# Forward pass of a hybrid LRU, RWKV and gated feed-forward model

A Trainium2 kernel in Tile, and a series of changes to it. Each change is traced through the code, then its result is given.

Weights stream from DRAM into the 21 slots of tag `b4`, where `weights_split` turns each raw piece that the plan does not flag into a float32r high part and a remainder, and `mm3` forms three products per block on TensorE. By default `project_gen` accumulates four output blocks in four PSUM banks over four chunks of weights, calls `evac` on the last chunk and yields after every block of a chunk. `project` spends each yield by calling `background`, which advances queued generators such as `blocks()`, `gate_weights()` and `scale()` by whole steps, so the place where an instruction enters the program depends on these step counts. Dependencies between engines follow from that program order: a read waits for a write only if the write was issued before it. While `self.starting` is true, `pin` additionally keeps chosen instructions in program order.

## The inputs

The reference program's inputs, by name, type and shape:

~~~text
x: float32 [1, 512, 1024]
lru_norm: float32 [1, 1024]
lru_w_in: float32 [1, 1024, 2048]
lru_b_in: float32 [1, 2048]
lru_conv_w: float32 [1, 4, 1024]
lru_conv_b: float32 [1, 1024]
lru_gate_w: float32 [1, 2, 16, 64, 64]
lru_gate_b: float32 [1, 2, 16, 64]
lru_lambda: float32 [1, 1024]
lru_w_out: float32 [1, 1024, 1024]
lru_b_out: float32 [1, 1024]
rwkv_norm: float32 [1, 1024]
rwkv_mix: float32 [1, 6, 1024]
rwkv_w_rkv: float32 [1, 3, 1024, 1024]
rwkv_w0: float32 [1, 1024]
rwkv_w1: float32 [1, 1024, 64]
rwkv_w2: float32 [1, 64, 1024]
rwkv_a0: float32 [1, 1024]
rwkv_a1: float32 [1, 1024, 64]
rwkv_a2: float32 [1, 64, 1024]
rwkv_g1: float32 [1, 1024, 160]
rwkv_g2: float32 [1, 160, 1024]
rwkv_k_k: float32 [1, 1024]
rwkv_k_a: float32 [1, 1024]
rwkv_r_k: float32 [1, 16, 64]
rwkv_ln_w: float32 [1, 1024]
rwkv_ln_b: float32 [1, 1024]
rwkv_w_out: float32 [1, 1024, 1024]
ffn_norm: float32 [2, 1024]
ffn_w_up: float32 [2, 1024, 6144]
ffn_conv_w: float32 [2, 3, 3072]
ffn_conv_b: float32 [2, 3072]
ffn_w_down: float32 [2, 3072, 1024]
final_norm: float32 [1024]
~~~

## The kernel

This version passes the check below. Parts that the changes do not touch are left out, as marked.

~~~python
from contextlib import ExitStack
import concourse.bass as bass
import concourse.tile as tile
from concourse import mybir
from concourse.masks import make_identity
F32 = mybir.dt.float32
F32R = mybir.dt.float32r
AF = mybir.ActivationFunctionType
ALU = mybir.AluOpType
AX = mybir.AxisListType
PSUM = bass.MemoryType.PSUM
DRAM = bass.MemoryType.DRAM
NOSYNC = mybir.DependencyInfo(mybir.DependencyClass.NoSync, mybir.DependencyReason.DATA)
P = 128
D = 1024
T = 512
KB = D // P
DFF = 3072
FB = DFF // P
C = 64
NC = T // C
EPS = 1e-6
GN_EPS = 64e-5
DECAY_C = 0.6065306597126334
N4 = 21
WARM = 17
HALVES = (3, 5, 7, 9, 11)
PARAMS = [
    [("lru_b_in", 16), ("lru_conv_w", 32), ("lru_conv_b", 8),
     ("lru_gate_b", 16), ("lru_lambda", 8), ("lru_b_out", 8),
     ("rwkv_norm", 8), ("rwkv_w0", 8), ("rwkv_a0", 8), ("rwkv_k_k", 8), ("lru_norm", 8)],
    [("rwkv_mix", 48), ("rwkv_k_a", 8), ("rwkv_r_k", 8), ("rwkv_ln_w", 8),
     ("rwkv_ln_b", 8), ("ffn_norm", 16)],
    [("ffn_conv_w0", 72), ("ffn_conv_b0", 24)],
# ... lines 35 to 37 left out
    def full(name, lead, groups):
        for g in groups:
            for k in range(0, 8, 2):
                yield name, lead, k * P, g * 512, 2
# ... lines 42 to 59 left out
class Kernel:
    def __init__(self, ctx, tc, I, out):
        self.ctx, self.tc, self.nc, self.I, self.out = ctx, tc, tc.nc, I, out
    def mm3(self, ps, w, x, start, stop, more=False):
        wh, wl = w
        xh, xl = x
        mm = lambda *a, **kw: self.nc.tensor.matmul(ps, *a, skip_group_check=more, **kw)
        mm(wh, xh, start=start, stop=False)
        mm(wh, xl, start=False, stop=False)
        mm(wl, xh, start=False, stop=stop)
    def push(self, task, lane=0):
        self.tasks[lane].append(task)
    def background(self, n, lane=0):
        tasks = self.tasks[lane]
        self.due[lane] += n
        while self.due[lane] >= 1:
            self.due[lane] -= 1
            while tasks and next(tasks[0], None) is None:
                tasks.pop(0)
    def need(self, what):
        while what not in self.done:
            self.background(1)
    def drain(self):
        for lane, tasks in enumerate(self.tasks):
            while tasks:
                self.background(1, lane)
        self.due = [0, 0, 0]
    def bank(self, name="ps"):
        return self.psum.tile([P, 512], F32, tag="bank", name=name, bufs=8)
    def b4(self, dt, shape, name):
        return self.xsp.tile([P] + list(shape), dt, tag="b4", name=name, bufs=N4)
    def pair(self, name):
        t = self.b4(F32R, (2, T), name)
        return t[:, 0], t[:, 1]
    def split(self, src, hi, lo, dve=False, pin=False):
        put = (self.nc.vector.tensor_copy if dve else self.nc.scalar.copy)(hi, src)
        if pin:
            self.tc.keep_in_program_order(put)
        self.pin(put)
        self.pin(self.nc.vector.tensor_tensor(lo, src, hi.bitcast(F32), ALU.subtract))
    def pin(self, ins):
        return self.tc.keep_in_program_order(ins) if self.starting else ins
    def plan_weights(self):
        I = self.I
        plan = []
        self.quads = []
        index = {key: i for i, key in enumerate(pieces())}
        def piece(w, r0, c0, k):
            return I["weights"][index[w + (r0, c0, k)]].rearrange("p (k c) -> p k c", k=k)
        def add(w, r0, c0, k=2):
            plan.append((piece(w, r0, c0, k), k, False, None))
        def full(w, groups, rows=8):
            for g in groups:
                for k in range(0, rows, 2):
                    add(w, k * P, g * 512)
        def ffn(l):
            up, dn = ("ffn_w_up", (l,)), ("ffn_w_down", (l,))
            def gu(six):
                for n in range(2 * six, 2 * six + 2):
                    self.quads.append(len(plan))
                    a = lambda i, j: piece(up, j * 512, (1 - i) * DFF + n * 256, 4)
                    if n in HALVES:
                        for first, more in (((0, 0), None), ((1, 1), (1, 0)), ((0, 1), None), ((1, 0), (0, 0)), ((1, 1), None)):
                            plan.append((a(*first), 4, True, more and a(*more)))
                    else:
                        for i, j in ((1, 0), (0, 0), (1, 1), (0, 1)):
                            plan.append((a(i, j), 4, False, None))
                self.quads.append(len(plan))
            def dd(row, n):
                for g in range(2):
                    for k in range(0, n, 2):
                        add(dn, row + k * P, g * 512)
            gu(0)
            for six in range(1, 6):
                gu(six)
                if six < 5:
                    dd((six - 1) * 512, 4)
            dd(2048, 8)
        full(("lru_w_in", (0,)), [2, 3, 0, 1])
        full(("lru_w_out", (0,)), [0, 1])
        ffn(0)
        for i in (1, 0):
            full(("rwkv_w_rkv", (0, i)), [0, 1])
        for g in range(4):
            for k in range(0, 8, 4):
                add(("rwkv_w_rkv", (0, 2)), k * P, g * 256, 4)
        for h in range(2):
            for g in range(4):
                add(("rwkv_w_out", (0,)), h * 512, g * 256, 4)
        ffn(1)
        self.plan = plan
        self.loaded, self.splitted = {}, {}
        self.n_load = self.n_split = self.n_used = 0
    def weights_load(self, upto):
        while self.n_load < min(upto, len(self.plan)):
            i = self.n_load
            src, k, _, more = self.plan[i]
            raw = self.b4(F32, (k, D // k), f"raw{i}")
            if i:
                self.nc.sync.dma_start(raw, src)
            else:
                for j in range(k):
                    self.nc.sync.dma_start(raw[:, j], src[:, j])
                    if j == 0:
                        self.nc.sync.dma_start(self.pv[:, 0:P], self.I["params"][:, 0:P])
            if more is not None:
                self.nc.gpsimd.dma_start(raw, more, accum_op=ALU.add)
            self.loaded[i] = raw
            self.n_load += 1
    def weights_split(self, upto, pin=False, between=None):
        while self.n_split < min(upto, len(self.plan)):
            i = self.n_split
            if self.plan[i][2]:
                self.n_split += 1
                continue
            self.weights_load(i + 1)
            raw = self.loaded.pop(i)
            k = self.plan[i][1]
            hi = self.b4(F32R, (k, D // k), f"wh{i}")
            lo = self.b4(F32R, (k, D // k), f"wl{i}")
            for j in range(k) if i == 0 else [slice(0, k)]:
                self.split(raw[:, j], hi[:, j], lo[:, j], pin=pin)
                if j == 0:
                    between()
            self.splitted[i] = (hi, lo)
            self.n_split += 1
    def next_weights(self, ahead=2):
        while self.plan[self.n_used][2]:
            self.n_used += 1
        i = self.n_used
        self.weights_load(i + 3)
        self.weights_split(i + ahead)
        self.n_used += 1
        return self.splitted.pop(i)
    def project_gen(self, xs, evac, nob=4, kb=8, kc=2, join=2, early=None, x0=0, ahead=2):
        pss = [self.bank(f"acc{o}") for o in range(nob)]
        n = kb // kc
        for cs in [[c] for c in range(n - join)] + [list(range(max(n - join, 0), n))]:
            first = early and cs[0] == 0
            ws = [self.next_weights(1 if first else ahead) for _ in cs]
            if first:
                (wh, wl), = ws
                for o in range(nob):
                    self.mm3(pss[o], (wh[:, 0, o * P : (o + 1) * P], wl[:, 0, o * P : (o + 1) * P]), xs[0], True, False)
                early()
                self.weights_split(2, pin=True)
            for o in range(nob):
                for c, (wh, wl) in zip(cs, ws):
                    for k in range(1 if first else 0, kc):
                        kk = c * kc + k
                        self.mm3(pss[o], (wh[:, k, o * P : (o + 1) * P], wl[:, k, o * P : (o + 1) * P]),
                                 xs[x0 + kk], kk == 0, kk == kb - 1)
                        if k % 2:
                            if kk == kb - 1:
                                evac(o, pss[o])
                            last = o == nob - 1 and k == kc - 1 and c == cs[-1]
                            half = len(cs) == 2 and 2 * o + 2 == nob and k == kc - 1 and c == cs[-1]
                            yield c + 1 if last else c if half else 0
    def project(self, *args, after=None, rate=2, rate1=0, **kw):
        for c in self.project_gen(*args, **kw):
            self.background(rate)
            self.background(rate1, 1)
            if c and after:
                after(c - 1)
    def setup(self):
        self.tasks, self.due, self.done, self.starting = ([], [], []), [0, 0, 0], set(), True
        nc, tc, ctx = self.nc, self.tc, self.ctx
        self.const = ctx.enter_context(tc.tile_pool(name="const", bufs=1))
        self.psum = ctx.enter_context(tc.tile_pool(name="psum", bufs=1, space=PSUM))
        self.xsp = ctx.enter_context(tc.tile_pool(name="xsp", bufs=1))
        dram = ctx.enter_context(tc.tile_pool(name="dram", bufs=1, space=DRAM))
        self.xd = dram.tile([P, KB, T], F32, name="xd")
        self.tgd = dram.tile([160, T], F32, name="tgd")
        c = self.const
        self.x = c.tile([P, KB, T], F32, tag="x", name="x", bufs=1)
        c.tile([P, 24], F32, name="pad")
        self.ident = c.tile([P, P], F32, name="ident")
        make_identity(nc, self.ident)
        self.inv_d = c.tile([P, 1], F32, name="inv_d")
        nc.vector.memset(self.inv_d, 1.0 / D)
        self.mhalf = c.tile([P, 1], F32, name="mhalf")
        nc.scalar.mul(self.mhalf, self.inv_d, -0.5 * D)
        self.pv = c.tile([P, 4 * P], F32, name="pv")
        self.col = {}
        for g, group in enumerate(PARAMS):
            r = 0
            for name, n in group:
                self.col[name] = g * P + r
                r += n
    def params_rest(self):
        nc = self.nc
        self.om = self.const.tile([P, 48], F32, name="om")
        self.oka = self.const.tile([P, 8], F32, name="oka")
        self.nkk = self.const.tile([P, 8], F32, name="nkk")
        pin = self.tc.keep_in_program_order
        pin(nc.vector.tensor_scalar(self.om, self.vec("rwkv_mix", 0, 48), -1.0, 1.0, ALU.mult, ALU.add))
        pin(nc.vector.tensor_scalar(self.oka, self.vec("rwkv_k_a", 0, 8), -1.0, 1.0, ALU.mult, ALU.add))
        pin(nc.vector.tensor_scalar(self.nkk, self.vec("rwkv_k_k", 0, 8), -1.0, None, ALU.mult))
        yield 1
    def vec(self, name, i, n=1):
        c = self.col[name] + i
        return self.pv[:, c : c + n]
    def norm_begin(self):
        self.sqacc = self.xsp.tile([P, T], F32, tag="sq", name="sqacc", bufs=3)
    def scaled_block(self, cb, gain, room=None):
        nc = self.nc
        xb = self.x[:, cb, :]
        hi, lo = room or self.pair(f"xs{cb}")
        self.pin(nc.scalar.mul(hi, xb, gain))
        self.pin(nc.vector.scalar_tensor_tensor(lo, xb, gain, hi.bitcast(F32), ALU.mult, ALU.subtract))
        return hi, lo
    def norm_block(self, cb, gain, room=None):
        x = self.scaled_block(cb, gain, room)
        self.squares(cb)
        return x
    def squares(self, cb):
        nc, xb = self.nc, self.x[:, cb, :]
        if cb == 0:
            self.pin(nc.scalar.activation(self.sqacc, xb, AF.Square))
        else:
            sq = self.xsp.tile([P, T], F32, tag="sq", name="sq", bufs=3)
            self.pin(nc.scalar.activation(sq, xb, AF.Square))
            self.pin(nc.vector.tensor_tensor(self.sqacc, self.sqacc, sq, ALU.add))
    def norm_end(self, rbs):
        nc = self.nc
        ps = self.bank("ssq")
        for b in range(4):
            nc.tensor.matmul(ps[:, b : b + 1], self.sqacc[:, b * P : (b + 1) * P], self.inv_d, start=True, stop=True)
        ms = self.xsp.tile([P, 4], F32, tag="ms", name="ms", bufs=2)
        nc.vector.tensor_scalar(ms, ps[:, :4], EPS, None, ALU.add)
        yield from self.inverse_root(ms, rbs)
    def inverse_root(self, ms, rbs):
        nc = self.nc
        rs = self.rs = self.xsp.tile([P, 4], F32, tag="rs", name="rs", bufs=2)
        nc.gpsimd.tensor_tensor(rs, ms, self.mhalf.to_broadcast([P, 4]), ALU.pow)
        yield 1
        pb = self.bank("rbc")
        for b in range(4):
            nc.tensor.matmul(pb[:, b * P : (b + 1) * P], rs[:, b : b + 1].to_broadcast([P, P]), self.ident, start=True, stop=True)
        rb = self.xsp.tile([P, T], F32, tag="sq", name="rb", bufs=3)
        nc.scalar.copy(rb, pb)
        rbs.append(rb)
        yield 1
    def load_x(self):
        nc = self.nc
        xT = self.I["xT"]
        nc.scalar.dma_start(self.x[:, 0], xT[:, 0])
        self.weights_load(1)
        nc.sync.dma_start(self.x[:, 1], xT[:, 1])
        for i in range(1, 4):
            self.weights_load(i + 1)
            nc.sync.dma_start(self.x[:, 2 * i : 2 * i + 2], xT[:, 2 * i : 2 * i + 2])
        nc.sync.dma_start(self.pv[:, P:], self.I["params"][:, P:])
        ps = self.bank("warm")
        for i in range(WARM):
            nc.tensor.transpose(ps[:, i % 4 * P : i % 4 * P + P], self.ident, self.ident)
        self.norm_begin()
        xs = []
        def block(cb):
            xs.append(self.scaled_block(cb, self.vec("lru_norm", cb)))
        return xs, block
    def lru(self):
        nc, tc, I = self.nc, self.tc, self.I
        xs, block = self.load_x()
        with tc.tile_pool(name="lru", bufs=1) as pool:
            def t(tag, bufs, dt=F32, n=T):
                return pool.tile([P, n], dt, tag=tag, name=tag, bufs=bufs)
            self.weights_split(1, between=lambda: block(0))
            def blocks():
                for cb in range(2, KB):
                    block(cb)
                    self.squares(cb - 2)
                    yield 1
                for cb in range(KB - 2, KB):
                    self.squares(cb)
                    yield 1
            pool.tile([P, 56], F32, name="pad")
            gh = pool.tile([P, 8, P], F32R, name="gh")
            gl = pool.tile([P, 8, P], F32R, name="gl")
            nsp, sp, hsp, cb2, nb, gbi = (pool.tile([P, 8], F32, name=n) for n in ("nsp8", "sp8", "hsp8", "cb2", "nb", "gbi"))
            half = lambda e: slice(e * 64, e * 64 + 64)
            inorder = {}
            def behind(name, ins):
                if name in inorder:
                    tc.add_manual_dep(ins.ins, inorder[name].ins.name, NOSYNC, reason="tables")
                return ins
            def gate_weights():
                lam = self.vec("lru_lambda", 0, 8)
                y, s, s2 = (pool.tile([P, 8], F32, name=n) for n in ("spy", "sps", "sps2"))
                self.pin(nc.scalar.activation(y, lam, AF.Abs))
                nc.scalar.activation(y, y, AF.Exp, scale=-1.0)
                nc.vector.tensor_scalar(s, y, 2.0, None, ALU.add)
                nc.vector.reciprocal(s, s)
                nc.vector.tensor_tensor(s, s, y, ALU.mult)
                nc.vector.tensor_tensor(s2, s, s, ALU.mult)
                nc.vector.tensor_scalar(sp, s2, 1.0 / 17, None, ALU.mult)
                yield 1
                for j in range(7, 0, -1):
                    nc.vector.scalar_tensor_tensor(sp, sp, 1.0 / (2 * j + 1), s2, ALU.add, ALU.mult)
                nc.vector.tensor_scalar(sp, sp, 1.0, None, ALU.add)
                yield 1
                nc.vector.tensor_tensor(sp, sp, s, ALU.mult)
                nc.vector.tensor_scalar(sp, sp, 16.0, None, ALU.mult)
                nc.vector.tensor_scalar(s, lam, -8.0, 0.0, ALU.mult, ALU.max)
                nc.vector.tensor_tensor(sp, sp, s, ALU.add)
                nc.vector.tensor_scalar(nsp, sp, -1.0, None, ALU.mult)
                nc.vector.tensor_scalar(hsp, sp, 0.5, None, ALU.mult)
                bu = self.vec("lru_b_in", 8, 8)
                self.pin(nc.vector.tensor_tensor(cb2, self.vec("lru_conv_w", 0, 8), self.vec("lru_conv_w", 8, 8), ALU.add))
                for j in range(2, 4):
                    nc.vector.tensor_tensor(cb2, cb2, self.vec("lru_conv_w", 8 * j, 8), ALU.add)
                nc.vector.tensor_tensor(cb2, cb2, bu, ALU.mult)
                nc.vector.tensor_tensor(cb2, cb2, self.vec("lru_conv_b", 0, 8), ALU.add)
                self.pin(nc.vector.tensor_scalar(nb, bu, -1.0, None, ALU.mult))
                yield 1
                for e in range(2):
                    self.pin(nc.scalar.copy(gbi[half(1 - e)], self.vec("lru_gate_b", 8, 8)[half(e)]))
                yield from self.params_rest()
                graw = self.b4(F32, (8, P), "graw")
                nc.sync.dma_start(graw, I["gates"])
                yield 1
                yield 1
                self.split(graw, gh, gl)
                yield 1
            st, us, rbs = {}, {}, []
            def scale():
                root = self.norm_end(rbs)
                for step in (0, 1, 0, 0, 1):
                    if step:
                        next(root)
                    yield 1
            def first(c):
                if c == 1:
                    self.drain()
                    self.push(scale(), 1)
                    self.push(gate_weights())
                elif c == 2:
                    while not rbs:
                        self.background(1, 1)
                elif c == 3:
                    self.starting = False
            def take(b, ps):
                u = us[b] = t("u", 4, n=T + 3)
                nc.vector.tensor_copy(u[:, 0:3], nb[:, b : b + 1].to_broadcast([P, 3]))
                nc.vector.tensor_tensor(u[:, 3:], ps, rbs[0], ALU.mult)
            def gates(b):
                u = us.pop(b)
                xr = t("xr", 3)
                cw = lambda j: self.vec("lru_conv_w", j * 8 + b)
                nc.vector.tensor_scalar(xr, u[:, 0:T], cw(0), cb2[:, b : b + 1], ALU.mult, ALU.add)
                for j in range(1, 4):
                    nc.vector.scalar_tensor_tensor(xr, u[:, j : j + T], cw(j), xr, ALU.mult, ALU.add)
                yield 1
                xh, xl = t("xrs", 4, F32R), t("xrs", 4, F32R)
                self.split(xr, xh, xl)
                yield 1
                yield 1
                ps = [self.bank("pg") for _ in range(2)]
                for j, (w, x) in enumerate(((gh, xh), (gh, xl), (gl, xh))):
                    for e in range(2):
                        nc.tensor.matmul(ps[e], w[half(e), b, :], x[half(e)], start=j == 0, stop=j == 2, tile_position=(e * 64, 0))
                yield 1
                r, i, th = t("r", 6), t("i", 9), t("th", 6)
                for e in range(2):
                    h, o = half(e), half(1 - e)
                    behind("exp", nc.scalar.activation(r[h], ps[e][h], AF.Sigmoid, bias=self.vec("lru_gate_b", b)[h]))
                    behind("exp", nc.scalar.activation(i[h], ps[e][o], AF.Sigmoid, bias=gbi[o, b : b + 1]))
                yield 1
                inorder["th"] = behind("exp", nc.scalar.activation(th, r, AF.Tanh, scale=hsp[:, b : b + 1]))
                nc.vector.tensor_tensor(i, i, xr, ALU.mult)
                st[b] = (r, i, th)
                yield 1
            def recur(bs):
                for b in bs:
                    inorder["sqrt"] = behind("th", nc.scalar.activation(st[b][2], st[b][2], AF.Sqrt))
                    nc.vector.tensor_tensor(st[b][1], st[b][1], st[b][2], ALU.mult)
                    yield 1
                for b in bs:
                    r, i, th = st[b]
                    last = behind("sqrt", nc.scalar.activation(r, r, AF.Exp, scale=nsp[:, b : b + 1]))
                    nc.vector.scalar_tensor_tensor(i, r, 1.0, i, ALU.add, ALU.mult)
                    nc.vector.tensor_tensor_scan(i, r, i, 0.0, ALU.mult, ALU.add)
                    yield 1
                inorder["exp"] = last
            outs = {}
            yn = {}
            def branch(b, ps):
                yn[b] = t("yn", 4)
                nc.vector.tensor_tensor(yn[b], ps, rbs[0], ALU.mult)
            def gated(bs):
                for b in bs:
                    behind("exp", nc.scalar.activation(yn[b], yn[b], AF.Gelu_apprx_tanh, bias=self.vec("lru_b_in", b)))
                    yield 1
                for b in bs:
# ... lines 454 to 457 left out
                    else:
                        ox = pool.tile([P, 2, T], F32R, tag="out", name="out", bufs=4)
                        oh, ol = ox[:, 0], ox[:, 1]
                    self.split(hs, oh, ol)
                    outs[b] = (oh, ol)
                    yield 1
            self.push(blocks())
            for g in range(2):
                self.project(xs, lambda o, ps: take(g * 4 + o, ps), after=None if g else first, rate=1.2, rate1=0 if g else 1.2, join=2 if g else 1,
                             early=None if g else lambda: block(1))
                for b in (0, 1, 2, 3) if g == 0 else (4, 5):
                    self.push(gates(b))
            self.push(recur(range(4)))
            for b in (6, 7):
                self.push(gates(b))
            self.push(recur(range(4, 8)))
            for g in range(2):
                self.project(xs, lambda o, ps: branch(g * 4 + o, ps), rate=1.9)
                self.push(gated(range(g * 4, g * 4 + 4)))
            xs2 = {}
            self.norm_begin()
            def fin(b, ps):
                xb = self.x[:, b, :]
                nc.vector.scalar_tensor_tensor(xb, ps, self.vec("lru_b_out", b), xb, ALU.add, ALU.add)
                xs2[b] = self.norm_block(b, self.vec("ffn_norm", b))
            for g in range(2):
                self.project(outs, lambda o, ps: fin(g * 4 + o, ps), rate=1.7)
        return xs2
    def ffn(self, l, xs, finish, after=None):
        nc, tc = self.nc, self.tc
        last = l == 1
        with tc.tile_pool(name=f"ffn{l}", bufs=1) as pool:
            def t(tag, bufs, dt=F32, n=T):
                return pool.tile([P, n], dt, tag=tag, name=tag, bufs=bufs)
            rbs, norm = [], []
            gpads = [pool.tile([P, 2, T + 2], F32, name=f"gpad{i}") for i in range(2)]
            for u in gpads:
                nc.vector.memset(u[:, :, 0:2], 0.0)
            late = []
            xtok = None
            if last:
                xtok = pool.tile([P, 4, D], F32, name="xtok")
# ... lines 500 to 507 left out
            def start(c):
                if c == 0:
                    norm.append(self.norm_end(rbs))
                    next(norm[0])
                elif c == 1:
                    next(norm[0])
                    if last:
                        self.push(by_tokens())
            H = T // 2
            two = lambda ps: ps.rearrange("p (e t) -> p e t", e=2)
            sums = [pool.tile([P, 2, 4, H], F32R, tag="xt", name="xt", bufs=4) for _ in range(4)]
            gain = lambda b: self.vec("ffn_norm", l * 8 + b)
            def operands():
                n1, t2, t3, t4 = sums
                def parts(t, k, f):
                    nc.scalar.copy(t[:, 0, k], f)
                    nc.vector.tensor_tensor(t[:, 1, k], f, t[:, 0, k].bitcast(F32), ALU.subtract)
                stt = nc.vector.scalar_tensor_tensor
                minus = pool.tile([P, 4], F32, name="minus")
                nc.vector.tensor_scalar(minus, self.vec("ffn_norm", l * 8 + 4, 4), -1.0, None, ALU.mult)
                for k in range(4):
                    x1, x2 = self.x[:, k, :], self.x[:, 4 + k, :]
# ... lines 530 to 545 left out
            def hidden(n):
                if last and n // 2 % 2:
                    if n == 2:
                        self.drain()
                    if n % 2 == 0:
                        self.xhid = self.const.tile([P, 2, 2, 2, T], F32R, tag="x", name="hid", bufs=1)
                    return self.xhid[:, n % 2]
                if n == 0:
                    pool.tile([P, 16], F32, name="pad")
                return pool.tile([P, 2, 2, T], F32R, tag="hid", name="hid", bufs=2 if last else 4)
            rb = lambda u, v: rbs[0][:, u:v].unsqueeze(1).to_broadcast([P, 2, v - u])
            tt, stt = nc.vector.tensor_tensor, nc.vector.scalar_tensor_tensor
            class Pair:
                def __init__(pair, n):
                    pair.n, pair.gp = n, gpads[n % 2]
                    pair.w, pair.bank, pair.s = {}, {}, {}
                def gate(pair, e):
                    if not e:
                        pair.ge = pool.tile([P, 2, T], F32, tag="ge", name="ge", bufs=2)
# ... lines 565 to 571 left out
                def room(pair):
                    pair.hid = hidden(pair.n)
                    hids.extend((pair.hid[:, e, 0], pair.hid[:, e, 1]) for e in range(2))
            class Whole(Pair):
                order = (("G0", "U0", "G1", "U1"), ())
                def weights(pair, p):
                    pass
# ... lines 579 to 663 left out
            def ahead(j):
                while made[0] < min(j, len(seq)):
                    n, p = seq[made[0]]
                    if n not in pairs:
                        pairs[n] = kind(n)(n)
                    pairs[n].weights(p)
                    made[0] += 1
            def products(upto, more=2):
                while True:
                    n, p = seq[at[0]]
# ... lines 674 to 684 left out
                    if (n, p) == upto:
                        return
            def down(n, b0, blocks, between, then):
                final = n == 11
                pieces = blocks // 2
# ... lines 690 to 718 left out
                        def ev(o, ps):
                            b = g * 4 + o
                            xb = self.x[:, b, :]
                            nc.vector.tensor_tensor(xb, xb, ps, ALU.add)
                            if final:
                                finish(b, room)
                        def hook(c):
                            if not g and c == 0:
                                between()
                            elif not g and c == pieces - 1:
                                then()
                        self.project(hids, ev, kb=blocks, join=2 if g else 1, rate=0.5 if final else 2, after=hook, x0=b0)
            rooms = []
            def room(b):
                if b % 2 == 0:
                    rooms.append(pool.tile([P, 2, 2, T], F32R, tag="xt", name="hx", bufs=4))
                return rooms[-1][:, b % 2, 0], rooms[-1][:, b % 2, 1]
# ... lines 736 to 743 left out
    def lora_weights(self):
        nc, I = self.nc, self.I
        self.lora = {}
        def scaled(t, raw, vec, i, n):
            v = vec[:, i * 8 : i * 8 + 8].unsqueeze(2).to_broadcast([P, KB, n])
            nc.vector.tensor_tensor(t, raw, v, ALU.mult)
# ... lines 750 to 780 left out
    def rwkv(self):
        nc, tc = self.nc, self.tc
        x = self.x
        with tc.tile_pool(name="rbig", bufs=1) as big:
            big.tile([P, 32], F32, name="pad")
            PC = big.tile([P, KB, NC], F32, name="PC")
            selk = big.tile([P, KB, 32], F32, name="selk")
            early = [big.tile([P, 2, 2, T], F32R, tag=f"LT{i}", name=f"early{i}", bufs=1) for i in range(2)]
            again = lambda name, *shape, dt=F32: big.tile([P] + list(shape), dt, tag=name, name=name, bufs=1)
            self.LT, self.big = lambda i: again(f"LT{i}", 32, C), big
            with tc.tile_pool(name="rl", bufs=1) as pool:
                AR, BK = ([again(f"{part}{i}", 4, 4, 4 * C) for i in range(2)] for part in ("AR", "BK"))
                mk, mr = self.rwkv_lora_k(pool, AR, BK, early)
            LTs = {}
            with tc.tile_pool(name="rk", bufs=1) as pool:
                mv = self.rwkv_krv(pool, mk, mr, AR, BK, PC, selk, LTs)
            with tc.tile_pool(name="rch", bufs=1) as pool:
                return self.rwkv_chunks(pool, mv, AR, BK, PC, selk, LTs, again)
    def mix(self, i, cb, at=None, late=False, dve=(False, False)):
        nc, h = self.nc, self.x
        mt = self.xsp.tile([P, T], F32, tag="sq", name="mt", bufs=3)
# ... lines 802 to 812 left out
    def mixes(self, i, out):
        for cb in range(len(out), KB):
            out.append(self.mix(i, cb, late=True, dve=(False, True) if i == 0 else (True, False)))
            yield 1
    @staticmethod
    def inner(t, b):
        return t[b // 4][:, b % 4, :, C : 3 * C].rearrange("p c (q t) -> p c q t", t=C)
    @staticmethod
    def outer(t, b):
        return t[b // 4][:, b % 4].rearrange("p c (q t) -> p c q t", t=C)[:, :, 0::3, :]
    @staticmethod
    def bytok(t):
        return t.rearrange("p (c q t) -> p c q t", q=2, t=C)
    def rwkv_lora(self, xs):
        nc = self.nc
        self.drain()
        L = self.lora
# ... lines 830 to 832 left out
        norm = self.norm_end(rbs)
        def first(*keys):
            for key in keys:
                ps[key] = self.bank("l" + key)
            for cb in range(KB):
                for key in keys:
                    self.mm3(ps[key], w(key, cb), xs[cb], cb == 0, cb == KB - 1)
                if cb in (2, 3) and not rbs:
                    next(norm)
        def first_g2():
            ps["g2"] = self.bank("lg2")
            for cb in range(KB):
                xh, xl = xs[cb]
                nc.tensor.matmul(ps["g2"], L["g2"][:, cb].rearrange("p e n -> p (e n)"), xh, start=cb == 0, stop=cb == KB - 1)
            for cb in range(KB):
                nc.tensor.matmul(ps["g2"][0:64], L["g2"][:, cb, 0], xs[cb][1], start=False, stop=cb == KB - 1, skip_group_check=True)
        def mixes(n):
            for cb in range(len(self.mk), n):
                nc.vector.scalar_tensor_tensor(self.x[:, cb, :], self.x[:, cb, :], self.vec("rwkv_norm", cb), rbs[0], ALU.mult, ALU.mult)
                self.mk.append(self.mix(1, cb))
# ... lines 853 to 859 left out
    def rwkv_lora_k(self, pool, AR, BK, early):
        nc, I = self.nc, self.I
        (ps, rb), mk = self.first, self.mk
        def shifted(cur, old, name):
            f = pool.tile([P, T], F32, tag="lf", name=name, bufs=2)
            g = pool.tile([P, T + 1], F32, tag="lo", name=name, bufs=1)
            nc.vector.memset(g[:, 0:1], 0.0)
            nc.vector.tensor_tensor(g[:, 1:], old, rb, ALU.mult)
            nc.vector.tensor_tensor(f, cur, rb, ALU.mult)
            nc.vector.tensor_tensor(f, f, g[:, 0:T], ALU.add)
            return f
        tw, ta = pool.tile([P, T], F32R, name="tw"), pool.tile([P, T], F32R, name="ta")
# ... lines 872 to 879 left out
        def gate():
# ... lines 881 to 884 left out
            f2 = pool.tile([P, T], F32, tag="lf", name="lf2", bufs=2)[0:64]
            f3 = pool.tile([P, T + 1], F32, tag="lo", name="lf3", bufs=1)[0:32]
# ... lines 887 to 895 left out
        def second():
            keep = pool.tile([P, 2, C], F32, name="keep")
# ... lines 898 to 911 left out
            for b in range(KB):
# ... lines 913 to 918 left out
                sg = pool.tile([P, T], F32, tag="sg", name="sg", bufs=2)
# ... lines 920 to 928 left out
        def rest():
            for cb in range(4):
                v = early[cb // 2]
                mr.append(self.mix(0, cb, (v[:, cb % 2, 0], v[:, cb % 2, 1]), dve=(False, True)))
                yield 1
# ... lines 934 to 937 left out
    def rwkv_krv(self, pool, mk, mr, AR, BK, PC, selk, LTs):
        nc = self.nc
        def t(tag, bufs):
            return pool.tile([P, T], F32, tag=tag, name=tag, bufs=bufs)
        sel = pool.tile([P, 4, 40], F32, name="sel")
        n8 = pool.tile([P, 4, 40], F32, name="n8")
# ... lines 944 to 954 left out
        def selection():
            psb = self.bank("back")
            for j in range(4):
                nc.tensor.transpose(psb[0:40, j * P : (j + 1) * P], sel[:, j, :], self.ident)
            backs.append(self.b4(F32R, (4 * P,), "back")[0:40])
            nc.scalar.copy(backs[0], psb[0:40, :])
        ppads = [pool.tile([P, NC, C + 1], F32, name=f"ppad{i}") for i in range(2)]
# ... lines 962 to 1022 left out
        def ev_r(b, ps):
            self.need(("r", b))
            rr = self.outer(AR, b)
            nc.vector.tensor_tensor(rr, bytok(ps), rr, ALU.mult)
        def trail(i, out, counts):
            gen = self.mixes(i, out)
            return lambda c: [next(gen, None) for _ in range(counts[c])]
# ... lines 1030 to 1038 left out
        return mv
    def project_tokens(self, xs, evac):
        nc = self.nc
        pss = [self.bank(f"acc{o}").rearrange("p (e n) -> p e n", e=2) for o in range(2)]
# ... lines 1043 to 1057 left out
    def solve(self, H, AR, BK, LTs):
# ... lines 1059 to 1062 left out
        O = self.b4(F32, (32, 32), "O")
        if H:
            v = self.big.tile([P, 2, 32, 32], F32, tag="LT1", name="DA", bufs=1)
# ... lines 1066 to 1087 left out
        if not H:
            A = self.b4(F32, (32, 32), "A")
        nc.vector.transpose(A, D0.rearrange("p u t -> p t u"))
        tmp = D0.rearrange("p u t -> p (u t)")
        X = self.b4(F32, (32, 32), "X")
# ... lines 1093 to 1101 left out
        LT = LTs[H] = self.LT(H)
# ... lines 1103 to 1136 left out
    def rwkv_chunks(self, pool, mv, AR, BK, PC, selk, LTs, again):
        nc, tc, I = self.nc, self.tc, self.I
        V = self.x.rearrange("p k t -> p (k t)").rearrange("p (c n) -> p c n", c=4)
        half = lambda i: slice(i * 64, i * 64 + 64)
        rts = pool.tile([P, 4, C], F32, name="rts")
        e1 = pool.tile([P, 2, 2, C], F32, name="e1")
        decay = pool.tile([P, KB, 2, NC], F32, name="decay")
# ... lines 1144 to 1148 left out
        masks = pool.tile([P, 3, 2, C], F32, name="masks")
# ... lines 1150 to 1158 left out
        bons = [pool.tile([P, 4, 8], F32, name=f"bon{i}") for i in range(2)]
        def tokens(g):
            n = g * 256
            return self.project_tokens(mv, lambda e, ps: nc.scalar.copy(V[:, 2 * e : 2 * e + 2, n : n + 256], ps))
        def load_lnw(H):
            t = pool.tile([P, 8, C], F32, tag="lnw", name="lnw", bufs=1)
            nc.sync.dma_start(t.rearrange("p b i -> p (b i)"), I["rwkv_ln_w"][0, H * 512 : H * 512 + 512].unsqueeze(0).to_broadcast([P, 512]))
            lnws.append(t)
        def groups(n):
            out = []
            for g in range(2):
                m = n - g
                if 0 <= m < 2 * NC:
                    H, c = m // NC, m % NC
                    out.append((g, slice(2 * g, 2 * g + 2), H, c, c // 2, c % 2))
            return out
        def prep_begin(n):
            W, tu = self.b4(F32, (2, 4, P), "W"), self.b4(F32, (2, 4 * P), "tu")
            sets[n] = (W, *(tu[:, i].rearrange("p (i t) -> p i t", t=P) for i in range(2)))
            for g, bs, H, c, c2, q in groups(n):
                if c == 0:
                    nc.gpsimd.memset(tu[half(1 - q), 1, bs.start * P : bs.stop * P], 0.0)
        def prep_s(n):
            gs = groups(n)
            W = sets[n][0]
# ... lines 1184 to 1214 left out
        def fill(i):
            for lane in range(3):
                self.background(self.fills[lane][i], lane)
        def step(n, between):
# ... lines 1219 to 1275 left out
            for g, bs, H, c, c2, q in gs:
                if g == 0 and q == 0:
                    ytok[H, c2] = pool.tile([P, 4, P], F32, tag="ytok", name="ytok", bufs=3)
# ... lines 1279 to 1281 left out
        def tail(H, c2):
            y = ytok[H, c2].rearrange("p b (h i) -> p (b h) i", h=2)
            wide = lambda ap: ap.unsqueeze(2).to_broadcast([P, 8, C])
            sm = lambda name: self.xsp.tile([P, 8, C], F32, tag="sq", name=name, bufs=3)
            mu, var = (pool.tile([P, 8], F32, tag=k, name=k, bufs=2) for k in ("mu", "var"))
# ... lines 1287 to 1313 left out
        def bonus(H):
# ... lines 1315 to 1328 left out
            bt = self.xsp.tile([P, T], F32, tag="sq", name="bt", bufs=3)
# ... lines 1330 to 1337 left out
        def gate_weights():
            tg, tg2, w, w2 = (self.b4(F32, (n,), "g2raw") for n in (T, T, D, D))
            nc.sync.dma_start(tg, self.tgd[0:P, :])
            nc.sync.dma_start(w, I["rwkv_g2"][0, 0:P])
            for e in range(3):
                r = slice(e * 32, e * 32 + 32)
                nc.sync.dma_start(tg2[r], self.tgd[P:160, :])
                nc.sync.dma_start(w2[r], I["rwkv_g2"][0, P:160])
            for _ in range(6):
                yield 1
            tgs = self.pair("tgs")
            self.split(tg, *tgs)
            yield 1
            ts, ws = self.b4(F32R, (T,), "tgs2")[0:96], self.b4(F32R, (D,), "g2s")[0:96]
            for t, raw, r in ((ts, tg2, slice(32, 64)), (ws, w2, slice(64, 96))):
                nc.scalar.copy(t, raw[0:96])
                nc.vector.tensor_tensor(t[r], raw[r], t[r].bitcast(F32), ALU.subtract)
            yield 1
            wp = self.b4(F32R, (D,), "g2h"), self.b4(F32R, (D,), "g2l")
            self.split(w, *wp)
            g2.extend([tgs, ts, wp, ws])
            yield 1
        def gate_mm(b):
            tgs, ts, (ah, al), ws = g2
            s = slice(b * P, (b + 1) * P)
            ps = self.bank("pgt")
            self.mm3(ps, (ah[:, s], al[:, s]), tgs, True, False)
            nc.tensor.matmul(ps, ws[:, s], ts, start=False, stop=True)
            return ps
        def gate_mul(b, ps):
            yb = self.xsp.tile([P, T], F32, tag="sq", name="yg", bufs=3)
            nc.vector.tensor_tensor(yb.rearrange("p (c t) -> p c t", c=4), y[:, b], ps.rearrange("p (c t) -> p c t", c=4), ALU.mult)
            if b % 4 == 0:
                yv.append(again(f"BK{b // 4}", 4, 2, T, dt=F32R))
            ys[b] = yv[-1][:, b % 4, 0], yv[-1][:, b % 4, 1]
            self.split(yb, *ys[b])
# ... lines 1374 to 1379 left out
            def ev(b, ps):
                nc.vector.tensor_tensor(xr[:, b, :], xr[:, b, :], ps, ALU.add)
            for g in range(4):
                yield from self.project_gen(xs, lambda o, ps: ev(g * 2 + o, ps), 2, 4, 4)
        N = 2 * NC
# ... lines 1385 to 1407 left out
        def trail():
            for t in list(tails):
                if next(t) == 2:
                    tails.remove(t)
# ... lines 1412 to 1437 left out
        def fin(b, ps):
            nc.vector.tensor_tensor(self.x[:, b, :], xr[:, b, :], ps, ALU.add)
            xs[b] = self.norm_block(b, self.vec("ffn_norm", 8 + b))
# ... lines 1441 to 1444 left out
    def run(self):
# ... lines 1446 to 1450 left out
        def spill(b, room):
            nc.sync.dma_start(self.xd[:, b, :], self.x[:, b, :])
            hs.append(self.norm_block(b, self.vec("rwkv_norm", b), room(b)))
# ... lines 1454 to 1456 left out
        def finish(b, n, xt, pool):
            if not fgs:
                fgs.append(pool.tile([P, 2, D], F32, tag="xt", name="fg", bufs=4)[:, 0])
                nc.gpsimd.dma_start(fgs[0], self.I["final_norm"].unsqueeze(0).to_broadcast([P, D]))
                fgs.append(pool.tile([P, 4, 6], F32, name="fss"))
# ... lines 1462 to 1464 left out
            sq = self.xsp.tile([P, T], F32, tag="sq", name="fsq", bufs=3)
# ... lines 1466 to 1486 left out
def hybrid_kernel(tc, I, out):
    with ExitStack() as ctx:
        Kernel(ctx, tc, I, out).run()
_INS = ["rwkv_w2", "rwkv_a2", "rwkv_g2", "rwkv_ln_w", "final_norm"]
# ... lines 1491 to 1514 left out
def kernel(**inputs):
# ... lines 1516 to 1520 left out
    for name, a in layouts(inputs).items():
        a = _np.ascontiguousarray(a)
        arrays[f"in_{name}_dram"] = a
        aps[name] = nc.dram_tensor(f"in_{name}_dram", a.shape, mybir.dt.from_np(a.dtype), kind="ExternalInput").ap()
    out = nc.dram_tensor("out_0_dram", (1, T, D), F32, kind="ExternalOutput").ap()
# ... lines 1526 to 1530 left out
~~~

## The check

Each version is built for the chip and then run in the instruction-level simulator with its race detector on. The run must end, and the outputs must be finite and agree with the reference within bounds. A version can fail by a data race (a PSUM bank conflict among them), a semaphore race, a deadlock, NaN or inf, wrong values, a read of memory that it has not written, or a refusal by the build. The simulator fills memory that was never written with NaN and refuses most reads of bytes that still belong to an earlier tile. Tile gives a tile its slot at its first write; tiles of one tag take their slots in the order in which the code first writes them, while other ready work may be reordered; a deadlock over slots is found when the kernel is built.

## Change 1, to the kernel above

~~~diff
--- before.py
+++ after.py
@@ -23,7 +23,7 @@
 GN_EPS = 64e-5
 DECAY_C = 0.6065306597126334
 N4 = 21
-WARM = 17
+WARM = 19
 HALVES = (3, 5, 7, 9, 11)
 PARAMS = [
     [("lru_b_in", 16), ("lru_conv_w", 32), ("lru_conv_b", 8),
@@ -95,10 +95,7 @@
         put = (self.nc.vector.tensor_copy if dve else self.nc.scalar.copy)(hi, src)
         if pin:
             self.tc.keep_in_program_order(put)
-        self.pin(put)
-        self.pin(self.nc.vector.tensor_tensor(lo, src, hi.bitcast(F32), ALU.subtract))
-    def pin(self, ins):
-        return self.tc.keep_in_program_order(ins) if self.starting else ins
+        self.nc.vector.tensor_tensor(lo, src, hi.bitcast(F32), ALU.subtract)
     def plan_weights(self):
         I = self.I
         plan = []
@@ -166,7 +163,7 @@
                 self.nc.gpsimd.dma_start(raw, more, accum_op=ALU.add)
             self.loaded[i] = raw
             self.n_load += 1
-    def weights_split(self, upto, pin=False, between=None):
+    def weights_split(self, upto, pin=False):
         while self.n_split < min(upto, len(self.plan)):
             i = self.n_split
             if self.plan[i][2]:
@@ -179,8 +176,6 @@
             lo = self.b4(F32R, (k, D // k), f"wl{i}")
             for j in range(k) if i == 0 else [slice(0, k)]:
                 self.split(raw[:, j], hi[:, j], lo[:, j], pin=pin)
-                if j == 0:
-                    between()
             self.splitted[i] = (hi, lo)
             self.n_split += 1
     def next_weights(self, ahead=2):
@@ -222,7 +217,7 @@
             if c and after:
                 after(c - 1)
     def setup(self):
-        self.tasks, self.due, self.done, self.starting = ([], [], []), [0, 0, 0], set(), True
+        self.tasks, self.due, self.done = ([], [], []), [0, 0, 0], set()
         nc, tc, ctx = self.nc, self.tc, self.ctx
         self.const = ctx.enter_context(tc.tile_pool(name="const", bufs=1))
         self.psum = ctx.enter_context(tc.tile_pool(name="psum", bufs=1, space=PSUM))
@@ -251,10 +246,9 @@
         self.om = self.const.tile([P, 48], F32, name="om")
         self.oka = self.const.tile([P, 8], F32, name="oka")
         self.nkk = self.const.tile([P, 8], F32, name="nkk")
-        pin = self.tc.keep_in_program_order
-        pin(nc.vector.tensor_scalar(self.om, self.vec("rwkv_mix", 0, 48), -1.0, 1.0, ALU.mult, ALU.add))
-        pin(nc.vector.tensor_scalar(self.oka, self.vec("rwkv_k_a", 0, 8), -1.0, 1.0, ALU.mult, ALU.add))
-        pin(nc.vector.tensor_scalar(self.nkk, self.vec("rwkv_k_k", 0, 8), -1.0, None, ALU.mult))
+        nc.vector.tensor_scalar(self.om, self.vec("rwkv_mix", 0, 48), -1.0, 1.0, ALU.mult, ALU.add)
+        nc.vector.tensor_scalar(self.oka, self.vec("rwkv_k_a", 0, 8), -1.0, 1.0, ALU.mult, ALU.add)
+        nc.vector.tensor_scalar(self.nkk, self.vec("rwkv_k_k", 0, 8), -1.0, None, ALU.mult)
         yield 1
     def vec(self, name, i, n=1):
         c = self.col[name] + i
@@ -265,8 +259,8 @@
         nc = self.nc
         xb = self.x[:, cb, :]
         hi, lo = room or self.pair(f"xs{cb}")
-        self.pin(nc.scalar.mul(hi, xb, gain))
-        self.pin(nc.vector.scalar_tensor_tensor(lo, xb, gain, hi.bitcast(F32), ALU.mult, ALU.subtract))
+        nc.scalar.mul(hi, xb, gain)
+        nc.vector.scalar_tensor_tensor(lo, xb, gain, hi.bitcast(F32), ALU.mult, ALU.subtract)
         return hi, lo
     def norm_block(self, cb, gain, room=None):
         x = self.scaled_block(cb, gain, room)
@@ -275,11 +269,11 @@
     def squares(self, cb):
         nc, xb = self.nc, self.x[:, cb, :]
         if cb == 0:
-            self.pin(nc.scalar.activation(self.sqacc, xb, AF.Square))
+            nc.scalar.activation(self.sqacc, xb, AF.Square)
         else:
             sq = self.xsp.tile([P, T], F32, tag="sq", name="sq", bufs=3)
-            self.pin(nc.scalar.activation(sq, xb, AF.Square))
-            self.pin(nc.vector.tensor_tensor(self.sqacc, self.sqacc, sq, ALU.add))
+            nc.scalar.activation(sq, xb, AF.Square)
+            nc.vector.tensor_tensor(self.sqacc, self.sqacc, sq, ALU.add)
     def norm_end(self, rbs):
         nc = self.nc
         ps = self.bank("ssq")
@@ -324,7 +318,8 @@
         with tc.tile_pool(name="lru", bufs=1) as pool:
             def t(tag, bufs, dt=F32, n=T):
                 return pool.tile([P, n], dt, tag=tag, name=tag, bufs=bufs)
-            self.weights_split(1, between=lambda: block(0))
+            block(0)
+            self.weights_split(1)
             def blocks():
                 for cb in range(2, KB):
                     block(cb)
@@ -346,7 +341,7 @@
             def gate_weights():
                 lam = self.vec("lru_lambda", 0, 8)
                 y, s, s2 = (pool.tile([P, 8], F32, name=n) for n in ("spy", "sps", "sps2"))
-                self.pin(nc.scalar.activation(y, lam, AF.Abs))
+                nc.scalar.activation(y, lam, AF.Abs)
                 nc.scalar.activation(y, y, AF.Exp, scale=-1.0)
                 nc.vector.tensor_scalar(s, y, 2.0, None, ALU.add)
                 nc.vector.reciprocal(s, s)
@@ -365,15 +360,15 @@
                 nc.vector.tensor_scalar(nsp, sp, -1.0, None, ALU.mult)
                 nc.vector.tensor_scalar(hsp, sp, 0.5, None, ALU.mult)
                 bu = self.vec("lru_b_in", 8, 8)
-                self.pin(nc.vector.tensor_tensor(cb2, self.vec("lru_conv_w", 0, 8), self.vec("lru_conv_w", 8, 8), ALU.add))
+                nc.vector.tensor_tensor(cb2, self.vec("lru_conv_w", 0, 8), self.vec("lru_conv_w", 8, 8), ALU.add)
                 for j in range(2, 4):
                     nc.vector.tensor_tensor(cb2, cb2, self.vec("lru_conv_w", 8 * j, 8), ALU.add)
                 nc.vector.tensor_tensor(cb2, cb2, bu, ALU.mult)
                 nc.vector.tensor_tensor(cb2, cb2, self.vec("lru_conv_b", 0, 8), ALU.add)
-                self.pin(nc.vector.tensor_scalar(nb, bu, -1.0, None, ALU.mult))
+                nc.vector.tensor_scalar(nb, bu, -1.0, None, ALU.mult)
                 yield 1
                 for e in range(2):
-                    self.pin(nc.scalar.copy(gbi[half(1 - e)], self.vec("lru_gate_b", 8, 8)[half(e)]))
+                    nc.scalar.copy(gbi[half(1 - e)], self.vec("lru_gate_b", 8, 8)[half(e)])
                 yield from self.params_rest()
                 graw = self.b4(F32, (8, P), "graw")
                 nc.sync.dma_start(graw, I["gates"])
@@ -391,13 +386,11 @@
             def first(c):
                 if c == 1:
                     self.drain()
-                    self.push(scale(), 1)
+                    self.push(scale())
                     self.push(gate_weights())
                 elif c == 2:
                     while not rbs:
-                        self.background(1, 1)
-                elif c == 3:
-                    self.starting = False
+                        self.background(1)
             def take(b, ps):
                 u = us[b] = t("u", 4, n=T + 3)
                 nc.vector.tensor_copy(u[:, 0:3], nb[:, b : b + 1].to_broadcast([P, 3]))
~~~

The change drops the `pin` mechanism and most pinning, raises `WARM`, runs `block(0)` before `weights_split(1)`, and queues `scale()` ahead of `gate_weights()` on one lane. Two things are to be checked: whether `block(0)` and `weights_split(1)` first write their `b4` tiles in an order whose slots can be granted, and whether `gate_weights()` has written `nb` before `take` first reads it.

`load_x` has the DMAs write `raw0` to `raw3` in tag `b4`. `block(0)` then writes `xs0`, and `weights_split(1)` writes `wh0` and `wl0`. These are seven first writes against `N4 = 21` slots, so none waits for a release and the order is grantable.

`first(1)` runs after the eighth yield of `project_gen`. `drain()` sets `due` to zero, and lane 0 then holds `scale()` followed by `gate_weights()`. `scale()` yields five times. Yields nine to twelve add 1.2 each, which buys four steps, all spent in `scale()`. `first(2)` finds `rbs` empty and calls `background(1)` once; the fifth step fills `rbs` and the loop stops.

`gate_weights()` has not begun, and it writes `nb` only in its third step. Chunk 3 calls `evac` for `o` = 0 before its yield, so `take(0)` issues `nc.vector.tensor_copy(u[:, 0:3], nb[:, b : b + 1].to_broadcast([P, 3]))` ahead of the only write of `nb`. No dependency can make it wait, and it reads memory never written.

Verdict: it reads memory that it has not written, or goes out of bounds.

Result: the version read memory that it had not written, or went out of bounds.

~~~text
RuntimeError: Attempt to read data for sbuf tensor nb_136 (id: 25) accessed memory that's uninitialized
~~~

## Change 2, to the kernel above

~~~diff
--- before.py
+++ after.py
@@ -199,8 +199,10 @@
             ws = [self.next_weights(1 if first else ahead) for _ in cs]
             if first:
                 (wh, wl), = ws
-                for o in range(nob):
-                    self.mm3(pss[o], (wh[:, 0, o * P : (o + 1) * P], wl[:, 0, o * P : (o + 1) * P]), xs[0], True, False)
+                for part, (w, x) in enumerate(((wh, xs[0][0]), (wl, xs[0][0]), (wh, xs[0][1]))):
+                    for o in range(nob):
+                        ins = self.nc.tensor.matmul(pss[o], w[:, 0, o * P : (o + 1) * P], x, start=part == 0, stop=False)
+                        self.tc.keep_in_program_order(ins)
                 early()
                 self.weights_split(2, pin=True)
             for o in range(nob):
~~~

The change replaces the early `mm3` calls in `project_gen` by three passes over the `nob` banks, one per product, with every matmul kept in program order. Two things are to be checked: whether each `pss[o]` is started once and accumulates all three products while the other groups are open, and whether the pinned matmuls depend only on instructions that precede them in program order.

In the first pass `part` is 0 and `start=part == 0` opens `pss[0]` to `pss[3]` once each. Passes 1 and 2 use `start=False`. The operands are `wh` with `xs[0][0]`, `wl` with `xs[0][0]` and `wh` with `xs[0][1]`, the same three products as `mm3`. Each `bank` tile is 512 fp32 wide, one 2 KiB bank. The Trainium skill, "PSUM — Partial Sum Buffer", states that a starting matmul clears bits only in the bank it writes, so four open groups in four banks leave each other's sums alone. The later `mm3` calls begin at `kk` = 1, pass `kk == 0` as false, and stop at `kk` = 7.

The matmuls read the first half of `wh0` and `wl0`, written by `weights_split(1, between=lambda: block(0))`, and `xs[0]`, written by that `block(0)`. Both run before `project`. The banks are `warm` and `acc0` to `acc3`, five of eight slots, so no release is awaited. `early()` and `self.weights_split(2, pin=True)` follow the matmuls and feed none of them, so the pinned order contains no circle.

Verdict: it passes the check.

Result: the version passed the check.

## Change 3, on top of change 2

~~~diff
--- before.py
+++ after.py
@@ -288,7 +288,7 @@
         for b in range(4):
             nc.tensor.matmul(ps[:, b : b + 1], self.sqacc[:, b * P : (b + 1) * P], self.inv_d, start=True, stop=True)
         ms = self.xsp.tile([P, 4], F32, tag="ms", name="ms", bufs=2)
-        nc.vector.tensor_scalar(ms, ps[:, :4], EPS, None, ALU.add)
+        self.pin(nc.vector.tensor_scalar(ms, ps[:, :4], EPS, None, ALU.add))
         yield from self.inverse_root(ms, rbs)
     def inverse_root(self, ms, rbs):
         nc = self.nc
~~~

The change passes the `tensor_scalar` that writes `ms` in `norm_end` through `self.pin`, which keeps it in program order while `self.starting` is true. Two things are to be checked: whether everything this instruction waits for, from `sqacc` to the `ssq` bank, can finish without any later pinned instruction, and whether `self.starting` has the intended value at each call of `norm_end`.

The pinned `tensor_scalar` reads `ps[:, :4]`, filled by four matmuls over `self.sqacc` and `self.inv_d`. `squares(0)` to `squares(7)` are traced in `blocks()`, and `first(1)` calls `self.drain()` before `self.push(scale(), 1)`, so all their pinned instructions stand earlier. The bank order is `warm`, `acc0` to `acc3`, then `ssq`: the sixth of eight slots, with no release to await. `ms` takes the first of its two slots. Every input therefore comes from an earlier instruction, and the pins that follow, such as those on `cb2` and `nb` in the third step of `gate_weights`, supply none of them.

`norm_end` is a generator, so its body runs at the first `next(root)`, the second step of `scale()`, at yield ten of the first projection. `first(3)` clears `self.starting` only after yield sixteen, so the pin applies here. The calls in `start` of `ffn` and in `rwkv_lora` come after that projection; there `pin` returns the instruction unchanged, so the change adds no order to it.

Verdict: it passes the check.

Result: the version passed the check.
